# A change to a kernel

A Trainium2 kernel in raw Bass. Each change is traced through the code before it is run; then its result is given, and at the end why.

## The inputs

From the reference program:

~~~python
D_MODEL = 1024
BATCH = 1
SEQ = 1024
DEPTH = 1
DEC_BATCH = 8
DEC_SEQ = 1
PAST_LEN = 2048
PAGE_SIZE = 128
H_A = 8
HD_A = 64
D_A = H_A * HD_A
D_LORA_W = 64
D_LORA_A = 64
D_LORA_G = 128
GN_EPS = 64e-5
H_Q = 8
H_KV = 2
G_Q = H_Q // H_KV
HD_B = 64
D_B = H_Q * HD_B
WINDOW = 128
ATTN_BLOCK = 128
N_KEYS = 128
N_EXPERTS = N_KEYS * N_KEYS
PEER_HEADS = 8
PEER_DKEY = 256
PEER_HALF = PEER_DKEY // 2
PEER_TOPK = 16
PEER_BLOCK = 128
OFF_R = 0
OFF_K = OFF_R + D_A
OFF_V = OFF_K + D_A
OFF_WD = OFF_V + D_A
OFF_AD = OFF_WD + D_LORA_W
OFF_GD = OFF_AD + D_LORA_A
SHIFT_W = OFF_GD + D_LORA_G
OFF_Q = SHIFT_W
OFF_KB = OFF_Q + D_B
OFF_VB = OFF_KB + H_KV * HD_B
OFF_GA = OFF_VB + H_KV * HD_B
OFF_GB = OFF_GA + D_MODEL
D_IN = OFF_GB + D_MODEL
N_MOD = 6
LN_EPS = 1e-5
DEEPNORM_ALPHA = (2.0 * DEPTH) ** 0.25
DEEPNORM_BETA = (8.0 * DEPTH) ** -0.25
NEG_INF = -1e30
kernel_name = 'rwkv7_swa_sink_peer_deepnorm_step'
~~~

The reference program's inputs, by name, type and shape:

~~~text
x_prompt: float32 [1, 1024, 1024]
x_sample: float32 [8, 1, 1024]
state_wkv: float32 [1, 8, 8, 64, 64]
state_shift: float32 [1, 8, 1792]
cache_k_win: float32 [1, 8, 128, 2, 64]
cache_v_win: float32 [1, 8, 128, 2, 64]
c_prompt: float32 [1, 1024]
c_sample: float32 [8, 1024]
ln_in_g: float32 [1024]
ln_in_b: float32 [1024]
w_ada: float32 [1, 1024, 6144]
b_ada: float32 [1, 6144]
w_in: float32 [1, 1024, 4608]
mu_shift: float32 [1, 1792]
rwkv_w0: float32 [1, 512]
rwkv_w2: float32 [1, 64, 512]
rwkv_a0: float32 [1, 512]
rwkv_a2: float32 [1, 64, 512]
rwkv_g2: float32 [1, 128, 512]
rwkv_k_k: float32 [1, 512]
rwkv_k_a: float32 [1, 512]
rwkv_r_k: float32 [1, 8, 64]
rwkv_gn_g: float32 [1, 512]
rwkv_gn_b: float32 [1, 512]
attn_sinks: float32 [1, 8]
w_pa: float32 [1, 512, 1024]
w_pb: float32 [1, 512, 1024]
w_o: float32 [1, 1024, 1024]
ln1_g: float32 [1, 1024]
ln1_b: float32 [1, 1024]
peer_wq: float32 [1, 1024, 2048]
peer_sub_keys: float32 [1, 2, 128, 128]
peer_u: float32 [1, 16384, 1024]
peer_v: float32 [1, 16384, 1024]
ln2_g: float32 [1, 1024]
ln2_b: float32 [1, 1024]
~~~

## The kernel

This version passes the check below. Parts that the changes do not touch are left out, as marked.

~~~python
from contextlib import ExitStack
import concourse.bass as bass
from concourse import mybir
F32 = mybir.dt.float32
F32R = mybir.dt.float32r
BF16 = mybir.dt.bfloat16
U32 = mybir.dt.uint32
ALU = mybir.AluOpType
ACT = mybir.ActivationFunctionType
AX_X = mybir.AxisListType.X
P = 128
D = 1024
KD = D // P
TP = 1024
# ... lines 15 to 27 left out
WIN = 128
NB = TP // WIN
NEG = -1e30
NH = 8
TOPK = 16
NKEY = 128
# ... lines 34 to 37 left out
    at = 0
# ... lines 39 to 50 left out
SH_M, SC_M, GT_M, SH_F, SC_F, GT_F = (8 * i for i in range(6))
def carry(eng, sem):
    eng.sem_inc(sem, 1)
class Chain:
    def __init__(self, eng, sem):
        self.eng, self.sem, self.base, self.n = eng, sem, 0, 0
    def __call__(self, ins):
        self.n += 1
        ins.then_inc(self.sem, 1)
# ... lines 60 to 66 left out
def kernel_program(nc, io):
    with ExitStack() as top:
        def sb(stack, name, shape, dt=F32):
            return stack.enter_context(nc.sbuf_tensor(name, shape, dt))
        def pb(stack, name, shape, dt=F32):
            return stack.enter_context(nc.psum_tensor(name, shape, dt))
        def sm(stack, *names):
            sems = [nc.alloc_semaphore(n) for n in names]
            for s in sems:
                nc.gpsimd.sem_inc(s, 1)
            nc.all_engine_barrier()
            stack.callback(nc.clear_and_free_semaphores, sems)
            return sems
        def sems(stack, *names):
            out = [nc.alloc_semaphore(n) for n in names]
            nc.all_engine_barrier()
            stack.callback(nc.clear_and_free_semaphores, out)
            return out
# ... lines 85 to 87 left out
        env = dict(nc=nc, io=io, sb=sb, pb=pb, sm=sm, sems=sems, consts=consts, vecs=vecs, mod=mod)
        with ExitStack() as tokens:
# ... lines 90 to 120 left out
            env["sparse"] = Sparse(nc, io, sb, pb, sems, pr, consts)
# ... lines 122 to 125 left out
    at, n = CONST[name]
    return consts[:, at:at + n]
def vec(vecs, name, k=None):
    at, n = VEC[name]
# ... lines 130 to 133 left out
class Ada:
    def __init__(self, nc, sb, pb, sems, ph, consts, vecs, mod, c, slabs, first, count, tag):
        self.nc, self.consts, self.vecs, self.mod, self.c = nc, consts, vecs, mod, c
        self.slabs, self.slots, self.first, self.count = slabs, len(slabs), first, count
# ... lines 138 to 140 left out
        self.loaded = sems(ph, *(f"slab{q}_loaded_{tag}" for q in range(self.slots)))
        self.cleared, self.summed, self.row_ready, self.turned, self.biased = sems(
            ph, *(f"{n}_{tag}" for n in ("row_cleared", "slab_summed", "ada_row_ready", "ada_row_turned", "ada_biased")))
    def load(self, sp, io, n):
        if n >= self.slots:
            sp.wait_ge(self.summed, n - self.slots + 1)
        sp.dma_start(self.slabs[n % self.slots], io["w_ada"][n + self.first].rearrange("p (a k) n -> p a k n", a=2))\
            .then_inc(self.loaded[n % self.slots], 16)
    def clear(self, dve):
        self.nc.vector.memset(self.row_ps[:], 0.0).then_inc(self.cleared, 1)
    def product(self, pe, n):
        pe.wait_ge(self.loaded[n % self.slots], 16 * (n // self.slots + 1))
# ... lines 153 to 163 left out
    def turn(self, pe, n):
# ... lines 165 to 168 left out
        mm.then_inc(self.turned, 1)
    def rows(self, act, n):
        act.wait_ge(self.summed, n + 1)
        if n >= 2:
            act.wait_ge(self.turned, n - 1)
        self.nc.scalar.activation(self.row[:, n % 2], self.row_ps[:], ACT.Copy).then_inc(self.row_ready, 1)
    def bias(self, dve, scale_at):
        V = self.nc.vector
        at, size = 2 * self.first, 2 * self.count
        b_at = VEC["b_ada"][0] + at
        dve.wait_ge(self.turned, self.count)
# ... lines 180 to 185 left out
def modulation_and_input(nc, io, sb, pb, sm, sems, consts, vecs, mod, x, h, c, **_):
    with ExitStack() as ph:
# ... lines 188 to 190 left out
        ada = Ada(nc, sb, pb, sems, ph, consts, vecs, mod, c, slabs, 0, ADA_FIRST, "early")
        c_loaded, small_loaded, x0, x1, x2, sig_ready, silu_ready, x_stored = sems(
# ... lines 193 to 269 left out
class Norm:
# ... lines 271 to 296 left out
    def copy(self, act, t):
        act.wait_ge(self.mean_summed, t + 2)
        self.nc.scalar.activation(self.mean[:, t], self.mean_ps[t % 2][:, 0:TN], ACT.Copy).then_inc(self.mean_ready, 1)
# ... lines 300 to 312 left out
        V = self.nc.vector
# ... lines 314 to 329 left out
        V = self.nc.vector
# ... lines 331 to 336 left out
def rwkv_inputs(nc, io, sb, pb, sems, consts, vecs, x, h, ya, ob, kt, kh, bh, vt, sgd, pc, ws, **_):
# ... lines 338 to 354 left out
    with ExitStack() as ph:
        w = sb(ph, "w", [P, 3, KD, P])
        w_small = sb(ph, "w_small", [P, NP, P])
        before = sb(ph, "before", [P, 14, NS])
# ... lines 359 to 367 left out
        (lora_loaded, small_loaded, w0_loaded, w1_loaded, w2_loaded, projected, summed, taken, mixed, tanh_ready, sq_ready, rk_ready,
         scan_ready, exp_ready, exp_used, bonus_taken, turn_done, edges_ready, chain, out_done, side_stored) = sems(
# ... lines 370 to 375 left out
        with nc.Block() as block:
# ... lines 377 to 437 left out
            def _(act):
                S = nc.scalar
                for use in uses:
                    what, n = use
                    src = ps[place[use] % 2][:, :, 0:TN]
                    if what == "bonus":
                        p = n
                        decay = raw[p % 2][2]
                        for e, sign in enumerate((-DECAY, DECAY, -DECAY)):
# ... lines 447 to 449 left out
                            S.activation(decay[:, 1:], sz, ACT.Exp, scale=sign).then_inc(exp_ready, 1)
                        continue
                    act.wait_ge(summed, place[use] + 1)
                    if what == "in":
# ... lines 454 to 460 left out
                        S.activation(tiles(raw[p % 2][q][:, 1:]), src, ACT.Copy).then_inc(taken, 1)
# ... lines 462 to 467 left out
                    elif what == "side":
                        act.wait_ge(turn_done, NP - 1)
                        S.activation(tiles(raw[0][n][:, 1:]), src, ACT.Copy).then_inc(taken, 1)
# ... lines 471 to 542 left out
class Side:
    def __init__(self, nc, io, sb, pb, sm, ph, h, first, tag):
        self.nc, self.io, self.h, self.first = nc, io, h, first
# ... lines 546 to 567 left out
        for at in products:
# ... lines 569 to 577 left out
    def take(self, act, n, t):
# ... lines 579 to 581 left out
        self.nc.scalar.activation(self.out[:, t], self.ps[:, 0:TN], ACT.Copy).then_inc(self.taken, 1)
def rwkv_scan(nc, io, sb, pb, sm, consts, x, h, ya, kt, kh, bh, vt, pc, **_):
    NL = len(LEVELS)
    with ExitStack() as ph:
        room = x[:].rearrange("p k n -> p (k n)")
        at = [0]
# ... lines 588 to 642 left out
        with nc.Block() as block:
# ... lines 644 to 750 left out
            def _(act):
                S = nc.scalar
                def step(n, c, slot):
                    if n is not None:
# ... lines 755 to 757 left out
                        S.activation(tok[slot], tok_ps[:, 0:3], ACT.Copy).then_inc(tok_ready, 1)
                    if c is not None:
                        act.wait_ge(rhs_summed, c + 2)
                        S.activation(rhs, seq_ps[:, 0], ACT.Copy, scale=-1.0).then_inc(rhs_ready, 1)
                    for t in takes(0) if n is not None else ():
                        side.take(act, n, t)
                    for l in range(NL):
                        if n is not None:
                            act.wait_ge(q_summed, n * NL + (l + 2))
                            S.activation(q_sb[:], q_ps, ACT.Copy).then_inc(q_ready, 1)
                        if l == 0 and c is not None:
                            act.wait_ge(sa_summed, c + 2)
                            S.activation(sa, seq_ps[:, 1], ACT.Copy).then_inc(sa_ready, 1)
                            act.wait_ge(out_summed, c + 2)
                            S.activation(chunk(ya, c), seq_ps[:, 0], ACT.Copy).then_inc(y_ready, 1)
# ... lines 773 to 831 left out
def rwkv_samples(nc, io, sb, pb, sems, consts, vecs, mod, c, x, ya, ob, kt, kh, bh, vt, sgd, ws, **_):
    HALF = TP // 2
    with ExitStack() as ph:
# ... lines 835 to 839 left out
        ada = Ada(nc, sb, pb, sems, ph, consts, vecs, mod, c, slabs, ADA_FIRST, ADA_REST, "late")
# ... lines 841 to 846 left out
        (state_loaded, part_ready, part2_ready, decayed, rs_summed, rs_taken, grown, state_ready, out_done, stored) = sems(
            ph, "state_loaded", "part_ready", "part2_ready", "state_decayed", "samples_summed", "samples_taken", "state_grown",
            "new_state", "samples_done", "new_state_stored")
        (g2_loaded, mean_summed, centred, squared, var_summed, std_ready, inverted, spread_summed, scaled, shifted, gate_summed, gated,
         s_summed, s_step, s_squared, s_std) = sems(
            ph, "g2_loaded", "gn_mean_summed", "gn_centred", "gn_squared", "gn_var_summed", "gn_std_ready", "gn_inverted",
            "gn_spread", "gn_scaled", "gn_shifted", "gate_summed", "gated", "gn_s_summed", "gn_s_step", "gn_s_squared", "gn_s_std")
        WAYS = ((part, 0), (part2, NP), (part, 2 * NP))
# ... lines 855 to 870 left out
        with nc.Block() as block:
# ... lines 872 to 883 left out
            def _(pe):
                M = nc.tensor.matmul
                def sample_sums(way, p):
                    src, first = WAYS[way]
# ... lines 888 to 975 left out
            def _(dve):
# ... lines 977 to 1006 left out
                def scale(p):
# ... lines 1008 to 1019 left out
                def step(ins, n):
                    ins.then_inc(s_step, 1)
# ... lines 1022 to 1047 left out
def attention(nc, io, sb, pb, sm, consts, x, h, ob, **_):
    room = x[:].rearrange("p k n -> p (k n)")
    with ExitStack() as at:
        qkv = sb(at, "qkv", [P, 6, T])
        kt, vt = qkv[:, 4], qkv[:, 5]
        with ExitStack() as ph:
            k_pad = room[:, 0:WIN + TP]
            def score_rows(n):
                first = WIN + TP + n * NH * 2 * WIN
# ... lines 1057 to 1080 left out
            with nc.Block() as block:
# ... lines 1082 to 1168 left out
                def _(act):
                    S = nc.scalar
                    for r in range(2):
                        act.wait_ge(v_turned, r + 2)
                        S.activation(vtok[:, 1 + 4 * r:5 + 4 * r], pt_ps[:, :, 0], ACT.Copy).then_inc(v_taken, 1)
# ... lines 1174 to 1179 left out
                    def body(b, slot, beside):
                        for t in range(0 if beside is None else 2):
                            side.take(act, beside, t)
                        for half in range(2):
                            act.wait_ge(p_turned, b * 2 + half + 2)
                            S.activation(prob_t[:, 4 * half:4 * half + 4], pt_ps[:], ACT.Copy).then_inc(p_taken, 1)
# ... lines 1186 to 1188 left out
                        S.activation(ob[:, :, bass.ds(b * WIN, WIN)], ot_ps, ACT.Copy).then_inc(o_taken, 1)
# ... lines 1190 to 1194 left out
                def _(dve):
# ... lines 1196 to 1198 left out
                    def bias_and_max(b, slot, first=False):
                        m = stat[:, slot]
                        dve.wait_ge(scored, b + 2)
                        V.scalar_tensor_tensor(s[slot].rearrange("p a b -> p (a b)"), s_ps[:].rearrange("p a b -> p (a b)"),
                                               SCALE, bias[:, 0 if first else 1], ALU.mult, ALU.add).then_inc(biased, 1)
# ... lines 1204 to 1229 left out
        with ExitStack() as ph:
# ... lines 1231 to 1255 left out
            with nc.Block() as block:
# ... lines 1257 to 1292 left out
                def _(act):
                    S = nc.scalar
                    act.wait_ge(pe_step, 2)
                    for kv in range(2):
                        act.wait_ge(pe_step, 2)
                        S.activation(s_t[:, :, kv], st_ps[kv][:], ACT.Copy).then_inc(st_copied, 1)
# ... lines 1299 to 1301 left out
                    S.activation(vrow[:], v_ps[:], ACT.Copy).then_inc(act_step, 2)
# ... lines 1303 to 1306 left out
                    S.activation(pt[:].rearrange(flat), pt_ps[:], ACT.Copy).then_inc(act_step, 1)
                    act.wait_ge(pe_step, 6)
                    S.activation(row[:], row_ps[:], ACT.Copy).then_inc(act_step, 1)
# ... lines 1310 to 1337 left out
def merge(nc, io, sb, pb, sm, x, wo_raw, ya, ob, mh, ml, **_):
    SETS = 4
    with ExitStack() as ph:
# ... lines 1341 to 1351 left out
        with nc.Block() as block:
# ... lines 1353 to 1387 left out
            def _(act):
                with act.Fori(0, KD // TURN) as i:
                    for m in range(TURN):
                        act.wait_ge(g_loaded[m % 2], i * (TURN * 8) + (m // 2 * 16 + 17))
                        nc.scalar.activation(gate[:, m % 2], gate[:, m % 2], ACT.Sigmoid).then_inc(gates_ready, 1)
                        for n in range(m * NT, (m + 1) * NT):
                            act.wait_ge(used, i * (TURN * NT) + (n + SETS + 2))
                            nc.scalar.activation(mh[:, bass.ds(i * TURN + m, 1), n % NT * TN:(n % NT + 1) * TN],
                                                 whole[:, n % 2].unsqueeze(1), ACT.Copy).then_inc(high, 1)
# ... lines 1397 to 1421 left out
TDN = TP - TSP
TS = TSP + NS
SAMPLES = TSP // P
class Link:
    def __init__(self, eng, sem):
        self.eng, self.sem, self.n = eng, sem, 0
    def __call__(self, ins):
        self.n += 1
        ins.then_inc(self.sem, 1)
# ... lines 1431 to 1434 left out
def output_and_queries(nc, io, sb, pb, sems, consts, vecs, mod, x, wo_raw, wo_low, wo_high, mh, ml, hf, dh, dl, **_):
# ... lines 1436 to 1439 left out
    with ExitStack() as ph:
# ... lines 1441 to 1452 left out
        (o_high, o_low, o_summed, joined, part_ready, part_added, mean_summed, centred, squared, var_summed, rooted, inverted, multiplied, scaled,
         modulated, samples_scaled, samples_ready, x_stored, s_high, s_low, row_turned, row_taken, row0_stored, row1_stored) = sems(
# ... lines 1455 to 1457 left out
        (w0_loaded, w1_loaded, w_high, w_low, q_summed, q_taken, q0_stored, q1_stored, d_high, d_low) = sems(
# ... lines 1459 to 1470 left out
        with nc.Block() as block:
# ... lines 1472 to 1581 left out
            def _(act):
                S = nc.scalar
                def high(n):
# ... lines 1585 to 1587 left out
                    S.activation(wh[:, n % 2], raw[:, n % 2], ACT.Copy).then_inc(w_high, 1)
# ... lines 1589 to 1597 left out
                def modulate(j):
                    at = TILES[j][0]
                    for k in range(KD):
                        act.wait_ge(scaled, j * KD + k + 1)
                        S.activation(hf[:, k, HOME[j]:HOME[j] + PROMPT], x[:, k, at:at + PROMPT], ACT.Identity,
                                     scale=mod[:, SC_F + k, 0:1], bias=mod[:, SH_F + k, 0:1]).then_inc(modulated, 1)
                def turned_rows(i):
# ... lines 1605 to 1607 left out
                    for f in range(2):
                        act.wait_ge(row_turned, 2 * i + f + 1)
                        S.activation(rows[0:size, i % 2, f * HALF:(f + 1) * HALF], row_ps[f][0:size], ACT.Copy).then_inc(row_taken, 1)
                for n in range(KD):
                    S.activation(wo_high[:, n], wo_raw[:, n], ACT.Copy).then_inc(o_high, 1)
                high(0)
                high(1)
                for j in range(1, len(TILES)):
# ... lines 1616 to 1621 left out
                    if j < 3:
                        act.wait_ge(modulated, j * KD)
                        S.activation(sh[:, :, (j - 1) * 256:j * 256], hf[:, :, (j - 1) * 256:j * 256], ACT.Copy).then_inc(s_high, 1)
                act.wait_ge(o_summed, len(TILES) * KD)
                act.wait_ge(samples_ready, 1)
                S.activation(sh[:, :, TSP:TS], hsm[:], ACT.Copy).then_inc(s_high, 1)
# ... lines 1628 to 1630 left out
                for n in range(COUNT):
# ... lines 1632 to 1636 left out
                    S.activation(out[:, n % 2].rearrange("p (t n) -> p t n", t=2), ps[n % 2][:, :, 0:QT], ACT.Copy).then_inc(q_taken, 1)
                    if n == 1:
                        turned_rows(SAMPLES)
                    if n in (2, 3):
# ... lines 1641 to 1643 left out
                        S.activation(dh[:, k], hf[:, k, TS:T], ACT.Copy).then_inc(d_high, 1)
# ... lines 1645 to 1651 left out
            def _(dve):
# ... lines 1653 to 1673 left out
                def scale(j):
# ... lines 1675 to 1716 left out
GRP = 4
NSTEP = 4
U_SAMPLES = TSP
V_SAMPLES = TSP
class Sparse:
    def __init__(self, nc, io, sb, pb, sems, ph, consts):
# ... lines 1723 to 1739 left out
        self.u_landed = sems(ph, *(f"u{s}_landed" for s in range(RU)))
        self.v_landed = sems(ph, *(f"v{s}_landed" for s in range(RV)))
        (self.cleared, self.idx_ready, self.turned_ready, self.xt_loaded, self.dotted, self.gelu_done, self.weighed,
         self.w_turned, self.diag_ready, self.v_used, self.ff_taken, self.ff_stored, self.carried) = sems(
# ... lines 1744 to 1746 left out
        V = self.nc.vector
# ... lines 1748 to 1774 left out
    def gather_v(self, pool, n):
        if n >= RV:
            pool.wait_ge(self.v_used, (n - RV) // GRP + 1)
# ... lines 1778 to 1790 left out
        V = self.nc.vector
# ... lines 1792 to 1827 left out
    def spread(self, act, i, ps, taken):
        act.wait_ge(self.w_turned, i + 1)
        act.wait_ge(self.cleared, 3)
        if i >= 1:
            act.wait_ge(self.v_used, i * (P // GRP))
        diagonal = self.diag[:].rearrange("p (q m) c -> p q (m c)", m=NS)[:, :, 0:NS * NS:NS + 1]
        self.nc.scalar.activation(diagonal, ps.rearrange("p (q m) -> p q m", m=NS), ACT.Copy).then_inc(self.diag_ready, 1)
        act.wait_ge(self.diag_ready, i + 1)
        act.sem_inc(taken, 1)
    def combine(self, pe, g):
# ... lines 1838 to 1840 left out
        first, last = (g % 8 == 0, g % 8 == 7) if not samples else (n == V_SAMPLES, n > V_SAMPLES)
# ... lines 1842 to 1859 left out
    def take(self, act, step):
# ... lines 1861 to 1863 left out
        self.nc.scalar.activation(self.ff[:], self.ff_ps[:], ACT.Copy).then_inc(self.ff_taken, 1)
# ... lines 1865 to 1874 left out
        self.at = i * P if sparse else TS + i * P
# ... lines 1876 to 1879 left out
NQ = 2 * NH
# ... lines 1881 to 1883 left out
NGRP = P // GRP
GS = 16
GB = GS // GRP
GPAD = 1024
# ... lines 1888 to 1890 left out
class Feed:
    LATENCY, DOT = 5.0, 1.35
    def __init__(self, interval):
# ... lines 1894 to 1897 left out
        self.picked, self.turned, self.weighted = {}, {}, {}
        self.stage = {}
        self.rows_at = {0: 0.0}
        self.now = 0.0
# ... lines 1902 to 1905 left out
    def issue(self, now, out):
        while True:
            u_ok = self.nu < self.total_u and self.nu - self.du < RU and self.u_tile(self.nu) in self.picked
            if self.nu >= U_SAMPLES:
                u_ok = u_ok and SAMPLES in self.turned and (self.nu - self.du + 2 <= RU)
            v_ok = self.nv < self.total_v and self.nv - self.gv * GRP < RV and self.u_tile(self.nv) in self.turned \
                and self.nv <= self.nu - P
            if self.nu >= self.total_u:
                v_ok = self.nv < self.total_v and self.nv - self.gv * GRP < RV
# ... lines 1915 to 1917 left out
            if v_ok and (not u_ok or self.nv <= self.nu - P - GRP):
                out.append(("gather_v", self.nv))
                self.v_at[self.nv] = self.dma + self.LATENCY
                self.nv += 1
            else:
                for _ in range(1 if self.nu < U_SAMPLES else 2):
                    out.append(("gather_u", self.nu))
                    self.u_at[self.nu] = self.dma + self.LATENCY
                    self.nu += 1
    def dots(self, now, out):
        if self.du < self.nu and self.u_at[self.du] <= now:
# ... lines 1929 to 1931 left out
            out.append(("dot", n))
            self.du += 1 if n < U_SAMPLES else 2
            if self.du in [P * (q + 1) for q in range(SAMPLES)] or self.du == self.total_u:
                out.append(("gelu", i))
                if i + 1 < SAMPLES:
                    out.append(("rows", i + 1))
# ... lines 1938 to 1941 left out
    def weights(self, now, out, turn=True):
        for i, (what, at) in list(self.stage.items()):
            if at <= now:
                if what == "weigh":
                    out.append(("weigh", i))
# ... lines 1947 to 1949 left out
                elif what == "turn" and turn and self.gv * GRP >= i * P:
                    out.append(("turn_weights", i))
                    self.weighted[i] = now + 3.0
                    self.stage[i] = ("done", now)
    def groups(self, now, out):
        cost = 0.0
        while self.gv * GRP + GRP <= self.nv:
            i = self.u_tile(self.gv * GRP)
            if self.v_at[self.gv * GRP + GRP - 1] > now or self.weighted.get(i, 1e9) > now:
                break
            out.append(("combine", self.gv))
            self.gv += 1
            cost += 2.0
            if self.gv % 8 == 0 or self.gv * GRP == self.total_v:
                out.append(("take", self.step))
                self.step += 1
# ... lines 1966 to 1971 stand in the diff
    main = []
    groups = []
    for kind in SELECT:
        m = kind.m
        for step in range(STEPS):
            main.append(("select", m, step))
            if step == 1 and m:
                main.append(("finish", m - 1))
            if step == 2 and m:
                main.append(("turn", m - 1))
            if step == 4:
# ... lines 1983 to 1993 stand in the diff
            b, q = divmod(piece, PIECES)
            if q == 0 and b + 3 < BEATS:
                out.append(("load_u", b + 3))
            if q == 1 and b + 2 < BEATS:
                out.append(("split_u", b + 2))
            if q == 2 and b + 2 < BEATS:
                out.append(("low_u", b + 2))
# ... lines 2001 to 2007 stand in the diff
    for item in main:
        while True:
            feed.issue(now, out)
            feed.weights(now, out)
            pe += feed.groups(now, out)
            cost = feed.dots(now, out)
            if not cost:
# ... lines 2015 to 2017 left out
        if item[0] == "wait":
            now += item[1]
            continue
        out.append(item)
        if item[0] == "select":
            _, m, step = item
            now += 3.6 if SELECT[m].n == P else 2.6
            if m + 1 < NSEL and step == FETCH_STEP:
                if not SELECT[m + 1].sparse:
                    assert piece > NQ * PIECES
                out.append(("query", m + 1, 0))
            if m + 1 < NSEL and step == READ_STEP:
                out.append(("scores", m + 1, 0))
                out.append(("query", m + 1, 1))
            if m + 1 < NSEL and step == READ_STEP + 3:
                out.append(("scores", m + 1, 1))
        elif item[0] == "finish":
            kind = SELECT[item[1]]
            now += 1.5
            if kind.sparse and not kind.samples:
                feed.picked[kind.i] = now
        elif item[0] == "turn":
            kind = SELECT[item[1]]
            now += 0.5
# ... lines 2042 to 2051 stand in the diff
    return out
def peer_up(nc, io, sb, pb, sems, consts, dh, dl, sparse, feed, **_):
    order = plan_up(feed)
    fills = {}
    for e in order:
        if e[0] in ("scores", "turn", "turn_weights"):
            fills[e] = len(fills)
    with ExitStack() as ph:
# ... lines 2060 to 2066 left out
        keys = sb(ph, "keys", [P, 2, NKEY])
        qt = sb(ph, "qt", [P, HJ, P])
        s_in = sb(ph, "scores", [P, NJ, NKEY])
        s2 = sb(ph, "rest", [P, NJ, NKEY])
# ... lines 2071 to 2085 left out
        slot = sb(ph, "slot", [P, 3, NH, TOPK])
        expert = sb(ph, "expert", [P, P])
        total = sb(ph, "total", [P, 2, NH])
        slots = sb(ph, "slots", [P, 2, 3, P])
        first = sb(ph, "first", [P, 2, GRP, NKEY])
        second = sb(ph, "second", [P, 2, GRP, NKEY])
        gates = sb(ph, "gates", [P, 2, NKEY, GS])
        s_ps = pb(ph, "score_ps", [P, HJ, NKEY])
# ... lines 2094 to 2103 stand in the diff
            @block.sync
            def _(sp):
                sp.dma_start(keys[:], io["keys"]).then_inc(keys_loaded, 16)
                for e in order:
                    if e[0] == "load_u":
                        b = e[1]
                        if b >= 2:
                            sp.wait_ge(u_low, b - 1)
                        src = io["peer_wq"][b] if b < NQ else io["u"][b - NQ]
                        sp.dma_start(raw[:, b % 2], src).then_inc(u_loaded[b % 2], 16)
                    elif e[0] == "finish_u":
                        b = e[1]
                        sp.wait_ge(finished, b + 1)
                        dst = io["query_saved"][b, :, TS:T] if b < NQ else io["hidden_saved"][b - NQ]
                        sp.dma_start(dst, hid[:, b % 2]).then_inc(h_stored[b % 2], 16)
                    elif e[0] == "query":
                        _, m, half = e
                        if 2 * m + half:
                            sp.wait_ge(scored, 2 * m + half)
                        kind = SELECT[m]
                        if not kind.sparse:
                            for s in range(2):
# ... lines 2126 to 2132 stand in the diff
                    elif e[0] == "rows":
                        sparse.load_rows(sp, e[1])
                    elif e[0] == "take":
                        sparse.store(sp, e[1])
                for s in range(2):
                    sp.wait_ge(h_stored[s], 16 * (BEATS // 2))
                for s in range(2):
# ... lines 2140 to 2148 left out
            def _(pe):
# ... lines 2150 to 2154 left out
                for e in order:
# ... lines 2156 to 2174 left out
                    elif e[0] == "turn":
                        kind = SELECT[e[1]]
                        n = kind.n
                        pe.wait_ge(slots_ready, kind.m + 1)
                        room(e)
                        if kind.sparse:
                            mm = nc.tensor.transpose(flat_ps[:, 0:n], expert[0:n], ident[0:n, 0:n])
                        else:
                            for q in range(2):
                                nc.tensor.transpose(flat_ps[:, q * P:q * P + n], slot[0:n, q].rearrange("p h k -> p (h k)"),
                                                    ident[0:n, 0:n])
                        if not kind.sparse or kind.samples:
# ... lines 2187 to 2195 stand in the diff
                        for t in range(GRP):
                            mm = nc.tensor.matmul(g_ps[g % 2][:, t], second[:, g % 2, t], first[:, g % 2, t],
                                                  start=True, stop=True)
                        mm.then_inc(g_summed, 1)
                    elif e[0] == "turn_weights":
                        room(e)
                        sparse.turn(pe, e[1], flat_ps[:, 0:P])
# ... lines 2203 to 2205 left out
            def _(act):
                S = nc.scalar
                for e in order:
                    if e[0] == "split_u":
# ... lines 2210 to 2213 left out
                        S.activation(uh[:, b % RING], raw[:, b % 2], ACT.Copy).then_inc(u_high, 1)
                    elif e[0] == "finish_u":
# ... lines 2216 to 2219 left out
                        S.activation(hid[:, b % 2], ps[b % 2][:], ACT.Copy if b < NQ else ACT.Gelu).then_inc(finished, 1)
                    elif e[0] == "scores":
# ... lines 2222 to 2226 left out
                        S.activation(s_in[0:n, half * HJ:(half + 1) * HJ], s_ps[0:n], ACT.Copy).then_inc(s_taken, 1)
                    elif e[0] == "select" and e[2] == STEPS - 1:
                        m = e[1]
                        n = SELECT[m].n
                        act.wait_ge(exp_in, m + 1)
                        S.activation(slot[0:n, 2], slot[0:n, 2], ACT.Exp).then_inc(gate_ready, 1)
                    elif e[0] == "turn" and not SELECT[e[1]].sparse:
                        kind = SELECT[e[1]]
                        act.wait_ge(turned, kind.m + 1)
                        if kind.i >= 2:
                            act.wait_ge(second_ready, (kind.i - 1) * NGRP)
# ... lines 2238 to 2243 stand in the diff
                        if g % GB == 0 and b >= 2:
                            act.wait_ge(g_stored[b % 2], 16 * (b // 2))
                        S.activation(gates[:, b % 2, :, g % GB * GRP:(g % GB + 1) * GRP],
                                     g_ps[g % 2][:].rearrange("p t k -> p k t"), ACT.Copy).then_inc(g_taken, 1)
                    elif e[0] == "gelu":
                        sparse.gelu(act, e[1])
                    elif e[0] == "turn_weights":
# ... lines 2251 to 2254 left out
            def _(dve):
                link = Link(dve, chain)
                V = nc.vector
                def select(kind):
# ... lines 2259 to 2262 left out
                    iota = col(consts, "iota16")[0:n].unsqueeze(1).unsqueeze(1).to_broadcast(wide)
                    dve.wait_ge(s_taken, fills["scores", m, 1] + 1)
                    carry(dve, up_carried)
                    for j in range(NJ):
                        ins = V.max(out=best[0:n, j, 0:8], in_=s_in[0:n, j])
                    link(ins)
                    yield
                    for part in range(4):
                        carry(dve, up_carried)
                        for j in range(part * 4, part * 4 + 4):
                            V.max_index(out=best_at[0:n, j, 0:8], in_max=best[0:n, j, 0:8], in_values=s_in[0:n, j])
                            ins = V.match_replace(out=s2[0:n, j], in_to_replace=best[0:n, j, 0:8],
                                                  in_values=s_in[0:n, j], imm_value=-3e38)
                        if part == 3:
                            link(ins)
                            dve.sem_inc(read, 1)
                        yield
                    carry(dve, up_carried)
                    for j in range(NJ):
                        ins = V.max(out=best[0:n, j, 8:16], in_=s2[0:n, j])
                    link(ins)
                    yield
                    carry(dve, up_carried)
                    for j in range(NJ):
                        ins = V.max_index(out=best_at[0:n, j, 8:16], in_max=best[0:n, j, 8:16], in_values=s2[0:n, j])
                    link(ins)
                    link(V.tensor_copy(best_key[0:n], best_at[0:n]))
                    yield
                    for a0, a1, nb, at in ((0, AFIRST, TOPK, 0), (AFIRST, TOPK, AFIRST, EARLY)):
                        part = [n, NH, a1 - a0, nb]
                        ins = V.tensor_tensor(
                            cand[0:n, :, at:at + (a1 - a0) * nb].rearrange("p h (a b) -> p h a b", b=nb),
                            b4[:, :, 0, a0:a1].unsqueeze(3).to_broadcast(part),
                            b4[:, :, 1, 0:nb].unsqueeze(2).to_broadcast(part), ALU.add)
                    link(ins)
                    yield
                    carry(dve, up_carried)
                    for h in range(NH):
                        ins = V.max(out=top[0:n, h, 0:8], in_=cand[0:n, h])
                    link(ins)
                    yield
                    carry(dve, up_carried)
                    for h in range(NH):
                        V.max_index(out=top_at[0:n, h, 0:8], in_max=top[0:n, h, 0:8], in_values=cand[0:n, h])
                        ins = V.match_replace(out=cand2[0:n, h], in_to_replace=top[0:n, h, 0:8],
                                              in_values=cand[0:n, h], imm_value=-3e38)
                    link(ins)
                    yield
                    carry(dve, up_carried)
                    for h in range(NH):
                        ins = V.max(out=top[0:n, h, 8:16], in_=cand2[0:n, h])
                    link(ins)
                    carry(dve, up_carried)
                    for h in range(NH):
                        ins = V.max_index(out=top_at[0:n, h, 8:16], in_max=top[0:n, h, 8:16], in_values=cand2[0:n, h])
                    link(ins)
# ... lines 2319 to 2331 left out
                    if m:
                        dve.wait_ge(turned, m)
                    for q in range(2):
                        link(V.tensor_tensor(pick[0:n], half_pos[0:n, q].unsqueeze(3).to_broadcast(wide), iota,
                                             ALU.is_equal))
                        link(V.tensor_tensor(pick[0:n], pick[0:n], k4[:, :, q].unsqueeze(2).to_broadcast(wide), ALU.mult))
                        link(V.tensor_reduce(slot[0:n, q], pick[0:n], AX_X, ALU.add))
                        yield
                    link(V.tensor_tensor(slot[0:n, 2], top[0:n], top[0:n, :, 0:1].to_broadcast([n, NH, TOPK]), ALU.subtract))
                    dve.sem_inc(exp_in, 1)
                    yield
                def finish(kind):
                    m, n = kind.m, kind.n
                    dve.wait_ge(gate_ready, m + 1)
                    link(V.tensor_reduce(total[0:n, 0], slot[0:n, 2], AX_X, ALU.add))
                    link(V.reciprocal(total[0:n, 1], total[0:n, 0]))
                    share = total[0:n, 1].unsqueeze(2).to_broadcast([n, NH, TOPK])
                    if not kind.sparse:
                        V.tensor_tensor(slot[0:n, 2], slot[0:n, 2], share, ALU.mult).then_inc(slots_ready, 1)
                        return
                    flat = [slot[0:n, q].rearrange("p h k -> p (h k)") for q in range(2)]
                    link(V.scalar_tensor_tensor(expert[0:n], flat[0], float(NKEY), flat[1], ALU.mult, ALU.add))
                    if kind.samples:
                        V.tensor_tensor(slot[0:n, 2], slot[0:n, 2], share, ALU.mult).then_inc(slots_ready, 1)
# ... lines 2356 to 2360 left out
                    dve.sem_inc(slots_ready, 1)
                def take(kind, fill):
                    dve.wait_ge(turned, kind.m + 1)
# ... lines 2364 to 2372 left out
                for e in order:
# ... lines 2374 to 2381 left out
                        take(SELECT[e[1]], fills[e])
                    elif e[0] == "gates":
                        g = e[1]
                        d = g // NGRP
                        if g % NGRP == 0:
                            turn = next(k.m for k in SELECT if not k.sparse and k.i == d)
                            dve.wait_ge(s_taken, fills["turn", turn] + 1)
# ... lines 2389 to 2400 stand in the diff
                    elif e[0] == "low_u":
                        b = e[1]
                        dve.wait_ge(u_high, b + 1)
                        if b >= RING:
                            dve.wait_ge(summed, b - RING + 1)
                        V.tensor_tensor(ul[:, b % RING], raw[:, b % 2], uh[:, b % RING].bitcast(F32), ALU.subtract)\
                            .then_inc(u_low, 1)
# ... lines 2408 to 2412 left out
PAIRS = NKEY // GR
# ... lines 2414 to 2422 left out
def plan_down(feed):
    out = []
    POSITION = 1.5
    now, feed.interval = feed.now, DOWN_INTERVAL
# ... lines 2427 to 2431 left out
    def ends(turn):
        nonlocal folded
        while folded <= SAMPLES and feed.step >= (folded * NSTEP + NSTEP if folded < SAMPLES else SAMPLES * NSTEP + 1):
            later.append((now + 6.0, ("back", folded)))
            later.append((now + 13.0, ("fold", folded, 0)))
            later.append((now + 15.0, ("fold", folded, 1)))
            folded += 1
            if folded > SAMPLES:
                later.append((now + 16.0, ("load_dense",)))
                at = now + 18.0
                for group in ((0, 1), (2,)):
                    for stage in range(5):
                        for t in group:
                            later.append((at, ("end", t, stage)))
                            at += 2.5
                later.append((at, ("alpha",)))
        while later and later[0][0] <= now and (turn or later[0][1][0] != "fold"):
            out.append(later.pop(0)[1])
    def sparse_work(turn):
        nonlocal now
        ends(turn)
        while True:
            feed.issue(now, out)
            feed.weights(now, out, turn)
            now += feed.groups(now, out) * 0.5
# ... lines 2457 to 2460 left out
    for p in range(PAIRS):
        for q, block in enumerate(BLOCKS):
            if q == 0 and p:
                out.append(("add", p - 1, BLOCKS[6]))
# ... lines 2465 to 2467 left out
            if p + 1 < PAIRS and q in (2, 5):
                c = (p + 1) * GR + q // 4
                out += [("low_v", c), ("low_w", c)]
                if c + 2 < NKEY:
# ... lines 2472 to 2485 left out
def peer_down(nc, io, sb, pb, sems, consts, vecs, mod, dh, dl, sparse, feed, **_):
# ... lines 2487 to 2491 left out
    with ExitStack() as ph:
# ... lines 2493 to 2510 left out
        (v0, v1, h0, h1, g0, g1, v_high, v_low, weighted, w_high, w_low, summed, taken, cleared, kept, last_summed,
         xs_loaded, xd_loaded, r0, r1, ff_turned, ff_scaled, ff_added, dense_scaled, joined, ln_mean, ln_centred, ln_squared, ln_var,
         ln_root, ln_inverted, ln_multiplied, ln_scaled, ln_scaled_act, y_stored) = sems(
# ... lines 2514 to 2527 left out
        with nc.Block(no_gpsimd_drain=True) as block:
            @block.sync
            def _(sp):
                for e in order:
# ... lines 2532 to 2534 left out
                    if e[0] == "load_v":
                        c = e[1]
                        s, cut = c // GLOAD + 1, c % GLOAD - GWAIT
                        if c == 0:
                            sp.dma_start(g[:, 0], io["gates"][:, :, 0:GLOAD]).then_inc(g_loaded[0], 16)
# ... lines 2540 to 2550 left out
                        sp.dma_start(v_raw[:, c % 2], io["v"][c * NKEY:(c + 1) * NKEY]).then_inc(v_loaded[c % 2], 16)
# ... lines 2552 to 2563 left out
                    elif e[0] == "load_dense":
                        sp.wait_ge(sparse.v_used, (V_SAMPLES + NS) // GRP)
# ... lines 2566 to 2582 left out
            def _(act):
                S = nc.scalar
                for e in order:
                    if e[0] == "split_v":
# ... lines 2587 to 2591 left out
                        S.activation(vh[:, s, r], v_raw[:, c % 2], ACT.Copy).then_inc(v_high, 1)
                    elif e[0] == "weigh_v":
# ... lines 2594 to 2598 left out
                        S.activation(wh[:, s, r], prod[:, c % 2], ACT.Copy).then_inc(w_high, 1)
# ... lines 2600 to 2605 left out
                    elif e[0] == "alpha":
                        act.wait_ge(xd_loaded, 16)
                        for m in BLOCKS:
                            S.activation(xd[:, m], xd[:, m], ACT.Copy, scale=ALPHA).then_inc(dense_scaled, 1)
                    elif e[0] == "end" and e[2] == 2:
                        t = e[1]
                        act.wait_ge(ln_centred, t + 1)
                        act.wait_ge(sparse.v_used, (V_SAMPLES + NS) // GRP)
# ... lines 2614 to 2784 left out
        at, n = CONST[name]
# ... lines 2786 to 2800 left out
    put("iota", np.tile(np.arange(P), (P, 1)))
# ... lines 2802 to 2807 left out
def _host_inputs(v):
# ... lines 2809 to 2827 left out
        at, n = VEC[name]
# ... lines 2829 to 2843 left out
    gates = np.stack([colblocks(w[:, ga_at:gb_at]), colblocks(w[:, gb_at:])], 1).reshape(2 * KD, P, KD, P)
# ... lines 2845 to 2864 left out
    first = np.where(np.arange(2 * WIN) < WIN, NEG, b)
# ... lines 2866 to 2877 left out
def kernel(**inputs):
# ... lines 2879 to 2889 left out
    io["gates"] = nc.dram_tensor("gates_saved", [P, TDN * NKEY + GPAD], F32, kind="Internal").ap()[:, 0:TDN * NKEY]\
# ... lines 2891 to 2908 left out
~~~

## The check

Each version is built for the chip and then run in the instruction-level simulator with its race detector on. The run must end, and the outputs must be finite and agree with the reference within bounds. A version can fail by a data race, a semaphore race, a deadlock, NaN or inf, wrong values, a read of memory that it has not written, or a refusal by the build. The simulator fills memory that was never written with NaN and refuses most reads of bytes that still belong to an earlier tile. The race detector takes semaphore waits and drains, with what follows from them, as order. Queue order serves between TensorE's matmuls and transposes, except in the row-tile case below; on another engine it does not order a compute instruction's write after an earlier compute instruction's read, whatever the distance. It also counts as data races, when nothing orders them, two engines on one PSUM bank and 32-partition quadrant, reads included; two matmuls from different row tiles of one tiling mode into one bank and quadrant; and two Pool instructions in which different Q7 cores both read or both write the same 16 partitions, the cores being counted from each operand's start partition. A wait on an engine's compute instruction covers its earlier compute instructions. Most reads of SBUF or PSUM bytes last written under another tensor's name are refused, padding included.

## Change 1, to the kernel above

~~~diff
--- before.py
+++ after.py
@@ -1966,6 +1966,17 @@
         return cost
     def done(self):
         return self.gv * GRP >= self.total_v
+def gate_groups(i):
+    out = []
+    for n in range(NGRP + 2):
+        g = i * NGRP + n
+        if n < NGRP:
+            out.append(("gates", g))
+        if 0 < n <= NGRP:
+            out.append(("sum_gates", g - 1))
+        if n > 1:
+            out.append(("take_gates", g - 2))
+    return out
 def plan_up(feed):
     out = []
     QUICK, PIECE = 1.85, 2.2
@@ -1983,11 +1994,12 @@
                 main.extend(groups)
                 groups = []
         if not kind.sparse:
-            groups = [("gates", kind.i * NGRP + g) for g in range(NGRP)]
+            groups = gate_groups(kind.i)
     main += [("finish", NSEL - 1), ("turn", NSEL - 1), ("wait", 3.0)]
     main.extend(groups)
     now = pe = 0.0
     piece = 0
+    horizon = 0.0
     def pieces(now):
         nonlocal pe, piece
         while pe <= now and piece < BEATS * PIECES:
@@ -2001,7 +2013,7 @@
             out.append(("piece", b, q))
             if q == 0 and b:
                 out.append(("finish_u", b - 1))
-            pe = max(pe, now - 2 * PIECE) + (QUICK if b < NQ else PIECE)
+            pe = max(pe, (horizon or now) - 2 * PIECE) + (QUICK if b < NQ else PIECE)
             piece += 1
     out += [("rows", 0), ("load_u", 0), ("load_u", 1), ("split_u", 0), ("low_u", 0), ("query", 0, 0), ("scores", 0, 0),
             ("query", 0, 1), ("scores", 0, 1), ("load_u", 2), ("split_u", 1), ("low_u", 1)]
@@ -2042,10 +2054,12 @@
             if kind.sparse:
                 feed.turned[kind.i] = now
                 feed.picked.setdefault(kind.i, now)
-        else:
-            now += 2.3
+        elif item[0] == "gates":
+            now += 1.6
+        elif item[0] == "sum_gates":
             pe += 1.1
         pieces(now)
+    horizon = now
     pieces(1e9)
     out.append(("finish_u", BEATS - 1))
     feed.now = now
@@ -2094,10 +2108,10 @@
         g_ps = [pb(ph, f"gates_ps{s}", [P, GRP, NKEY]) for s in range(2)]
         flat_ps = s_ps[:].rearrange("p j n -> p (j n)")
         (keys_loaded, u0, u1, u_high, u_low, summed, finished, h0, h1, q_loaded, scored, s_taken, read, chain, exp_in,
-         gate_ready, slots_ready, turned, first_ready, second_ready, g_summed, g_taken, g0_stored, g1_stored, up_carried) = sems(
+         gate_ready, slots_ready, turned, first_even, first_ready, second_ready, g_summed, g_taken, g0_stored, g1_stored, up_carried) = sems(
             ph, "keys_loaded", "u0_loaded", "u1_loaded", "u_high_ready", "u_low_ready", "hid_summed", "hid_finished",
             "hid0_stored", "hid1_stored", "q_loaded", "peer_scored", "s_taken", "s_read", "select_chain", "exp_in", "gate_ready",
-            "slots_ready", "slots_turned", "first_ready", "second_ready", "gates_summed", "gates_taken", "gates0_stored", "gates1_stored",
+            "slots_ready", "slots_turned", "first_even", "first_ready", "second_ready", "gates_summed", "gates_taken", "gates0_stored", "gates1_stored",
             "up_carried")
         u_loaded, h_stored, g_stored = (u0, u1), (h0, h1), (g0_stored, g1_stored)
         with nc.Block(no_gpsimd_drain=True) as block:
@@ -2126,7 +2140,7 @@
                                 sp.wait_ge(h_stored[s], 16 * (NQ // 2))
                         sp.dma_start(qt[:, :, 0:kind.n], io["query_saved"][half * HJ:(half + 1) * HJ, :, kind.at:kind.at + kind.n]
                                      .rearrange("j p n -> p j n")).then_inc(q_loaded, 16)
-                    elif e[0] == "gates" and e[1] % GB == GB - 1:
+                    elif e[0] == "take_gates" and e[1] % GB == GB - 1:
                         b = e[1] // GB
                         sp.wait_ge(g_taken, e[1] + 1)
                         sp.dma_start(io["gates"][:, b], gates[:, b % 2]).then_inc(g_stored[b % 2], 16)
@@ -2187,9 +2201,9 @@
                             mm = nc.tensor.transpose(flat_ps[:, 2 * P:2 * P + n], slot[0:n, 2].rearrange("p h k -> p (h k)"),
                                                      ident[0:n, 0:n])
                         mm.then_inc(turned, 1)
-                    elif e[0] == "gates":
+                    elif e[0] == "sum_gates":
                         g = e[1]
-                        pe.wait_ge(first_ready, g + 1)
+                        pe.wait_ge(first_ready, GRP * (g + 1))
                         pe.wait_ge(second_ready, g + 1)
                         if g >= 2:
                             pe.wait_ge(g_taken, g - 1)
@@ -2238,6 +2252,13 @@
                         S.activation(slots[:, kind.i % 2], flat_ps[:, 0:3 * P].rearrange("p (q n) -> p q n", q=3), ACT.Copy)\
                             .then_inc(s_taken, 1)
                     elif e[0] == "gates":
+                        g = e[1]
+                        act.wait_ge(first_even, g + 1)
+                        for t in range(GRP):
+                            at = g % NGRP * GRP + t
+                            S.activation(first[:, g % 2, t], first[:, g % 2, t], ACT.Copy,
+                                         scale=slots[:, g // NGRP % 2, 2, at:at + 1]).then_inc(first_ready, 1)
+                    elif e[0] == "take_gates":
                         g = e[1]
                         b = g // GB
                         act.wait_ge(g_summed, g + 1)
@@ -2389,12 +2410,10 @@
                         if g >= 2:
                             dve.wait_ge(g_summed, g - 1)
                         iota = col(consts, "iota")
-                        for t in range(GRP):
-                            at = g % NGRP * GRP + t
-                            ins = V.tensor_scalar(first[:, g % 2, t], iota, slots[:, d % 2, 0, at:at + 1],
-                                                  slots[:, d % 2, 2, at:at + 1], ALU.is_equal, ALU.mult)
-                        ins.then_inc(first_ready, 1)
                         at = g % NGRP * GRP
+                        V.tensor_tensor(first[:, g % 2], iota.unsqueeze(1).to_broadcast([P, GRP, NKEY]),
+                                        slots[:, d % 2, 0, at:at + GRP].unsqueeze(2).to_broadcast([P, GRP, NKEY]),
+                                        ALU.is_equal).then_inc(first_even, 1)
                         V.tensor_tensor(second[:, g % 2], iota.unsqueeze(1).to_broadcast([P, GRP, NKEY]),
                                         slots[:, d % 2, 1, at:at + GRP].unsqueeze(2).to_broadcast([P, GRP, NKEY]),
                                         ALU.is_equal).then_inc(second_ready, 1)
~~~

### Trace

1. The hunks in order.
- `gate_groups(i)` is new. It emits `gates`, `sum_gates` and `take_gates` items, staggered by one and two groups.
- `groups = gate_groups(kind.i)` replaces a list of plain `gates` items.
- `horizon` enters the piece pacing.
- Planner costs: `gates` adds 1.6 to `now`, and `sum_gates` adds 1.1 to `pe`.
- Semaphore `first_even` is added, in the tuple and in the names.
- SP stores on `take_gates`.
- PE sums on `sum_gates` and waits for `first_ready` at `GRP * (g + 1)`.
- ACT scales `first` in place on `gates` and drains `g_ps` on `take_gates`.
- DVE builds `first` with one `tensor_tensor` instead of four `tensor_scalar`.

2. Item order. With NGRP = 32 (P 128, GRP 4), `range(34)` gives:
- n=0: gates 0.
- n=1: gates 1, sum 0.
- n=2: gates 2, sum 1, take 0.
- n=17: gates 17, sum 16, take 15.
- n=32: sum 31, take 30 (`n < NGRP` fails, `0 < n <= NGRP` holds).
- n=33: take 31.

Each group gets one item of each kind. For i = 1, g runs from 32 to 63, also once each.

3. Could the staggering deadlock? Each wait is placed against the item that meets it.
- DVE gates g waits `g_summed` >= g-1. That is sum g-2, emitted at n = g-1.
- ACT gates g waits `first_even` >= g+1, from DVE on the same item.
- PE sum g waits `first_ready` >= 4(g+1) and `second_ready` >= g+1, from item gates g one trip earlier. For g >= 2 it also waits `g_taken` >= g-1, from take g-2 at n = g, while sum g is at n = g+1.
- ACT take g waits `g_summed` >= g+1, from sum g one trip earlier.

At g = 2 the ACT queue runs gates 0, gates 1, gates 2, take 0. Gates 2 needs DVE gates 2, which needs sum 0. Sum 0 needs 4 on `first_ready`, which ACT gates 0 has already issued. No wait points to a later item, so there is no cycle. At the next dense tile, DVE gates 32 wants `g_summed` >= 31 and 32 exist.

4. Counts on `first_ready`. ACT issues GRP = 4 activations per group, each `.then_inc(first_ready, 1)`. That gives 4 after group 0, 8 after group 1 and 128 after group 31. PE asks for 4, 8 and 128. Only ACT increments it, so no other increment can meet the threshold. `first_even` gets one per group from DVE alone. The new semaphore's place agrees in both lists: after `turned` / "slots_turned" and before `first_ready`. The phase now allocates 26 beside Sparse's. `peer_down` allocates 35 names and also uses `sparse` semaphores, so the number is not a new peak.

5. The `first` buffer. For group g, DVE writes `first[:, g % 2]`, ACT reads and rewrites each t slice, and PE reads.
- DVE to ACT is `first_even`, and ACT to PE is `first_ready`.
- For reuse at g+2, DVE waits `g_summed` >= g+1. PE's group g matmuls stand behind ACT's four writes, so the DVE write follows both the ACT accesses and the PE read.
- ACT at g+2 waits for that DVE write, so ACT against ACT two groups apart is ordered too.
- The four in-place activations touch disjoint t slices.

`second` keeps its old order, since the DVE wait precedes it.

6. The `slots` read as scale. ACT writes `slots[:, kind.i % 2]` in the turn item, then later reads component 2 on its own queue. Is that read after write covered? The Trainium skill warns, for a ScalarE accumulator output used as the next op's scale, that same-engine order is not enough. Here DVE waits `s_taken` >= `fills["turn", turn] + 1` at `g % NGRP == 0`, and only then issues the build that increments `first_even`. ACT waits on `first_even`. The semaphore path is ACT write, `s_taken`, DVE, `first_even`, ACT read. Later groups of the tile follow in the same chain.

7. The reverse hazard is the sharper one: ACT overwrites `slots[:, i % 2]` for i >= 2 after its own reads for tile i-2, and queue order does not cover it. The turn waits `second_ready` >= `(kind.i - 1) * NGRP`, for i = 2 a value of 32. DVE's group 31 implies only `g_summed` >= 30, groups 0 to 29. The ACT reads of groups 30 and 31 are not covered by this wait alone.

8. What else orders those two? ACT take 31 waits `g_summed` >= 32. PE's sum 31 had waited `first_ready` >= 128, which covers all ACT scale reads of groups 0 to 31. So the turn is safe if take 31 comes before it on ACT. The planner places the turn of kind m at step 2 of kind m+1, and `main.extend(groups)` at step 4 of kind m+1. Groups of the preceding dense kind m-1 therefore entered at step 4 of kind m, before turn m. For i = 2, takes 0 to 31 and even 32 to 63 precede it. The last turn comes from `main += [... ("turn", NSEL - 1) ...]`, with its own groups after it and earlier groups long before. The gap from step 7 closes on `act.wait_ge(g_summed, g + 1)`.

9. PSUM. `g_ps[s]` holds 4 × 128 fp32 = 2 KiB, one bank. PE rewrites bank g%2 after `g_taken` >= g-1, which is take g-2. ACT reads after `g_summed`. While ACT reads bank 0 for take g, PE may write only the other bank for sum g+1; sum g+2 waits for `g_taken` >= g+1. The new ACT scaling touches SBUF only.

10. The store path. SP at take 3 waits `g_taken` >= 4 and stores b = 0. ACT take 8 (b = 2) waits `g_stored[0]` >= 16, the store issued at take 3, earlier in the order. At g = 12 (b = 3) it waits `g_stored[1]` >= 16, from take 7. Nothing still stores on the bare `gates` item.

11. Operands. The DVE build has output [P,4,128], iota broadcast over the middle dimension and slots [P,4] broadcast over the last: the form `second` uses. The ACT call takes SBUF fp32 [P,128] with a [P,1] scale. The Trainium skill describes scale as an immediate or a per-partition pointer for ACTIVATE. It says Copy has its own operand handling in the back end and does not state a ban on a pointer scale. The printed code gives a pointer scale only to Identity, so a small legality doubt stays. Values are unchanged: 0 or 1 times the weight, with component 2 and the same column `at`.

12. `horizon`. It is 0.0 during the loop, so `(horizon or now)` is `now`, as before. It is assigned in the enclosing function and only read in `pieces`, so the closure sees the final value. In `pieces(1e9)` the old pacing jumped to 1e9 - 4.4 and allowed about three pieces. The new pacing steps by 1.85 or 2.2 from the real time until `piece` reaches `BEATS * PIECES`, so every leftover piece is emitted. The last `finish_u` follows.

13. Planner times. `now` grows by 1.6 instead of 2.3 per group, so feed work may shift into `plan_down`, which calls `feed.issue`, `weights` and `groups`. The remaining down-side handlers are left out. Each feed item stays guarded by counts such as `nu - du < RU`. The assertion on `piece > NQ * PIECES` is first met at the fetch before the first dense kind, where no gate items have been planned, so the lower costs cannot affect it.

14. Weighing. Every new access has a semaphore path, counts match and no wait points forward. The riskiest access is the ACT overwrite of `slots` after its own scale reads, closed by the `g_summed` wait in `take_gates` together with the planner's placement. The remaining doubts are the pointer scale with Copy and the retimed feed. The forecast is a pass.

Verdict before the run: it passes the check (chance of passing: 87 in 100).

### Result

The version passed the check.

## Why change 1 passed

A near version deadlocked:

~~~text
DeadlockException: Deadlock detected!
simulate(): machine quiescent with 5 timeline(s) still parked — deadlock:
  The program has branches, so an instruction said to be still to come may never run.
  Core 0: ACT is stuck at I-17065 (EventSemaphore, just before kernel.py:2232): hid_summed (Sem130) is 132 and must be >= 144. Everything found on this core that adds to it has run; PE I-15225 (Matmult, kernel.py:2176) is the last in program order.
[cut]
~~~

From that version to this one:

~~~diff
--- before.py
+++ after.py
@@ -2000,4 +2000,5 @@
     now = pe = 0.0
     piece = 0
+    horizon = 0.0
     def pieces(now):
         nonlocal pe, piece
@@ -2013,5 +2014,5 @@
             if q == 0 and b:
                 out.append(("finish_u", b - 1))
-            pe = max(pe, now - 2 * PIECE) + (QUICK if b < NQ else PIECE)
+            pe = max(pe, (horizon or now) - 2 * PIECE) + (QUICK if b < NQ else PIECE)
             piece += 1
     out += [("rows", 0), ("load_u", 0), ("load_u", 1), ("split_u", 0), ("low_u", 0), ("query", 0, 0), ("scores", 0, 0),
@@ -2059,4 +2060,5 @@
             pe += 1.1
         pieces(now)
+    horizon = now
     pieces(1e9)
     out.append(("finish_u", BEATS - 1))
~~~

The delicate place is the tail of `plan_up`. Each dense group now adds 1.6 to `now` instead of 2.3, while `pe` still gains 1.1. Over the 32 groups of one dense tile `now` grows 22.4 less, so more pieces are left for `pieces(1e9)`.

In the near version that call paces by `max(pe, now - 2 * PIECE)` with `now` = 1e9. The first piece lifts `pe` to about 1e9 - 2.2, the second to about 1e9, and about a third ends `while pe <= now`. The other leftover pieces are never emitted. `finish_u` for `BEATS - 1` is appended regardless.

The message fits. `hid_summed` is 132, must be >= 144, and every increment found has run, so 12 are missing. PE has no further matmul that adds to it. ACT's wait is likely the one for that last `finish_u`; `BEATS` is not printed.

With `horizon = now` set before the call, `(horizon or now) - 2 * PIECE` stays near real plan time. `pe` then climbs 1.85 or 2.2 per piece, and the loop ends on `piece < BEATS * PIECES`. The deciding rule comes from the code: a wait is met only if the plan emits its increments. The message confirms it.

On a chip. No chip run of this version is shown, and a pass in the simulator leaves that open.

The trace in hindsight. The forecast was right. Step 12 decided it: it found that the old jump to 1e9 - 4.4 allowed about three pieces, and that the new pacing emits every leftover one. It did not tie this to the 1.6 cost noted in step 13, and step 14 named the `slots` overwrite as riskiest instead.

Step 4's 26 and 35 semaphores, step 7's groups 0 to 29 and step 10's waits recount correctly.

Steps 8 and 13 rest partly on left-out lines: the contents of `SELECT` and the down-side handlers. The pass settles for the build and simulator that `ACT.Copy` takes a `[P, 1]` scale, and that the retimed feed completes.

To carry over. When a change lowers the planned cost of work in a static scheduler, check that the final flush still emits every remaining item; trace its loop with the sentinel time, because a catch-up `max` can end it after a few trips while a later wait expects the full count.
